# A change to a kernel

A Trainium2 kernel in raw Bass. Each change is traced through the code before it is run; then its result is given, and at the end why.

## The inputs

From the reference program:

~~~python
D_MODEL = 1024
BATCH = 1
SEQ = 256
DEPTH = 2
GRID_W = 64
CTX_LEN = 256
EPS = 1e-6
ROPE_BASE = 10000.0
QBLK = 128
HEAD_DIM = 64
SWA_HEADS = 4
SWA_KV_HEADS = 2
WINDOW = 128
DIFF_HEADS = 4
DIFF_QK_DIM = 32
DIFF_V_DIM = 64
MLA_HEADS = 4
MLA_Q_RANK = 192
MLA_KV_RANK = 128
MLA_NOPE = 64
MLA_ROPE = 32
MLA_V = 64
GDN_HEADS = 4
GDN_DK = 64
GDN_DV = 64
GDN_CONV = 5
GDN_CHUNK = 64
GDN_QKV = 2 * GDN_HEADS * GDN_DK + GDN_HEADS * GDN_DV
N_EXPERTS = 64
N_GROUPS = 8
TOPK_GROUPS = 4
TOP_K = 6
EXPERT_FF = 256
SHARED_FF = 256
ROUTED_SCALE = 2.5
MOE_BLOCK = 128
IN_SPLITS = (
    SWA_HEADS * HEAD_DIM,
    SWA_KV_HEADS * HEAD_DIM,
    SWA_KV_HEADS * HEAD_DIM,
    DIFF_HEADS * 2 * DIFF_QK_DIM,
    DIFF_HEADS * 2 * DIFF_QK_DIM,
    DIFF_HEADS * DIFF_V_DIM,
    MLA_Q_RANK,
    MLA_KV_RANK,
    MLA_ROPE,
    GDN_QKV,
    GDN_HEADS * GDN_DV,
    GDN_HEADS,
    GDN_HEADS,
    GDN_HEADS,
    GDN_HEADS,
)
IN_WIDTH = sum(IN_SPLITS)
~~~

The reference program's inputs, by name, type and shape:

~~~text
x: float32 [1, 256, 1024]
c: float32 [1, 1024]
ctx: float32 [1, 256, 1024]
c_ctx: float32 [1024]
w_ada: float32 [2, 1024, 6144]
b_ada: float32 [2, 6144]
norm1_g: float32 [2, 1024]
norm2_g: float32 [2, 1024]
w_in: float32 [2, 1024, 2672]
w_out: float32 [2, 1024, 1024]
swa_sinks: float32 [2, 4]
diff_lq1: float32 [2, 32]
diff_lk1: float32 [2, 32]
diff_lq2: float32 [2, 32]
diff_lk2: float32 [2, 32]
diff_norm_g: float32 [2, 64]
mla_q_norm_g: float32 [2, 192]
mla_kv_norm_g: float32 [2, 128]
mla_w_uq: float32 [2, 192, 384]
mla_w_ukv: float32 [2, 128, 512]
gdn_conv_w: float32 [2, 5, 768]
gdn_a_log_f: float32 [2, 4]
gdn_a_log_b: float32 [2, 4]
gdn_dt_bias_f: float32 [2, 4]
gdn_dt_bias_b: float32 [2, 4]
gdn_norm_g: float32 [2, 64]
moe_w_router: float32 [2, 1024, 64]
moe_bias: float32 [2, 64]
moe_w_gate: float32 [2, 64, 1024, 256]
moe_w_up: float32 [2, 64, 1024, 256]
moe_w_down: float32 [2, 64, 256, 1024]
shared_w_gate: float32 [2, 1024, 256]
shared_w_up: float32 [2, 1024, 256]
shared_w_down: float32 [2, 256, 1024]
final_norm_g: float32 [1024]
~~~

## The kernel

This version passes the check below. Parts that the changes do not touch are left out, as marked.

~~~python
from contextlib import ExitStack
import math
import numpy as np
import concourse.bass as bass
from concourse import mybir
from concourse.alu_op_type import AluOpType as ALU
ACT = mybir.ActivationFunctionType
AX = mybir.AxisListType
F32 = mybir.dt.float32
I32 = mybir.dt.int32
P = 128
D, KD = 1024, 1024 // P
# ... lines 13 to 22 left out
HALF = CAP // 2
# ... lines 24 to 71 left out
    same = r // 16 == q // 16
# ... lines 73 to 99 left out
PHASE = {'lam': 'mod', 'rope': 'proj', 'lat': 'proj', 'tr': 'turn', 'up': 'turn', 'tm': 'turn', 'kf': 'turn', 'pad': 'turn',
         'dif': 'att', 'conv': 'gdn', 'gate': 'gdn', 'qk': 'gdn', 'gt': 'gdn', 'gq': 'gdn', 'gc': 'gdn',
# ... lines 102 to 141 left out
def build(nc, io, out, known):
    with ExitStack() as ctx:
        st = Steps(nc, ctx, known)
        done, after = st.done, st.after
# ... lines 146 to 164 left out
        bank = [ctx.enter_context(nc.psum_tensor(f'bank{b}', [P, 512], F32)) for b in range(8)]
        def C(name):
            return cst[:, CO[name][0]:CO[name][1]]
# ... lines 168 to 178 left out
        ident, ones = C('ident'), C('ones')
# ... lines 180 to 187 left out
        DZ, at = area(0, NT, 272)
        GP, at_gdn = area(at, 6, 520)
        x_rows, _ = area(at_gdn, NT, D)
        AV, at = area(at_gdn, NT, 128)
        BV, at = area(at, NT, 256)
# ... lines 193 to 202 left out
        QAT, at = area(at_qa, 2, T)
        KAT, at = area(at, T)
        RW, _ = area(at + T, 2, 768)
        RWH, _ = area(at + T, 4, 384)
        DQT, at = area(at, 2, T)
# ... lines 208 to 210 left out
        DKT, at = area(at, 2, T)
        CV, _ = area(at, 6, T)
        PX = [PX3[:, q] for q in range(3)] + [area(at + 512, 512)[0]] + [ring[:, 2 * SLOT + 2048 + 512 * q:2 * SLOT + 2560 + 512 * q] for q in range(4)]
        CQT, at = area(at, 2, T, parts=96)
        CKT, at = area(at, T)
        KV, at = area(at, NT, 512)
        at_kf = at
        KF, at = area(at_kf, NT * 4, 96)
        PXT, _ = area(at_kf, 4, 512)
        SM, at = area(at, 512)
        NEGM, at = area(at, NT, 16)
        SUMS, at = area(at, NT, 16)
        RINV, at = area(at, NT, 16)
        ESINK, at = area(at, NT, 4)
        SST, at = area(at, NT, 4)
        GT, _ = area(NT * 272, NT, 768)
        at = at_gdn + 6 * T
        GQ, at = area(at, NT, 512, parts=64)
        GK, at = area(at, NT, 512, parts=64)
        at_w = at + 8 * NT * 8
        GA, at = area(ARENA - 256, NT, 8)
        GG, at = area(at, NT, 8)
        GB, at = area(at, NT, 8)
        GC, at = area(at, NT, 8)
        GN, at = area(at, NT, 8)
        GW, _ = area(at, NT * 8)
        GD, at = area(at, NT, 8)
        EG, at = area(at, NT, 8)
        EKD, at = area(at, NT, 8)
# ... lines 240 to 245 left out
        for n in ('r', 'x0', 'x2'):
            for w in W:
                w[n] = blocks.pop()
        for n in (('cum', 'att'), ('dec', 'kd'), ('b', 'bt'), ('z', 'n'), ('b2', 'b2t'), ('b4', 'b4t'), ('b8', 'm'), ('mt', 'm2t'),
                  ('imt', 'attt'), ('qg', 'qgt'), ('kdec', 'wt'), ('vnew', 'u'), ('s0', 's1'), ('s2', 'stmp')):
# ... lines 251 to 254 left out
        WK, at = area(0, NT, 6)
        WS, at = area(at, NT)
        VT, at = (arena[0:NE, at:at + T], at + T)
        LST, at = (arena[0:NE, at:at + T], at + T)
        LEFT, at = area(at, 1)
        COLS = NE * (T // CAP + 1)
        KEYS, at = area(at, NE, parts=NE)
        PERM, at = area(at, NE, parts=NE)
        RANKC, at = area(at, 8, parts=NE)
        MASK, at = area(at, NT, NE)
        EID, at = area(at, NE, parts=1, dt=I32)
        CODI, at = (arena[:, at:at + COLS].bitcast(I32), at + COLS)
        TOKI, at = (arena[:, at:at + COLS].bitcast(I32), at + COLS)
        cix, at = (arena[:, at:at + 3].bitcast(I32), at + 3)
        tix, at = (arena[:, at:at + 3].bitcast(I32), at + 3)
        at_sh = at
        HR, _ = area(at_sh, NT, D)
        xg, at = area(at, 3, D)
        SH1, _ = area(at + 2 * T, 2, T)
        SH2, _ = area(at + 4 * T, 2, T)
        xgT, at = area(at, 2, D)
        sg, at = area(at, 2, FF)
        hh, at = area(at, 2, FF)
        hhT, at = area(at, 2, FF)
        extra_at, fifth_at = ARENA - SLOT, ARENA - 2 * SLOT
        assert at <= fifth_at, (at, fifth_at)
        rstd2_s, at = area(fifth_at, T)
        rstd2_t, at = area(at, T)
        LG, at = area(at, NT, 64)
        CH, at = area(at, NT, 64)
        TOP8, at = area(at, NT * 8, 8)
        GSC, at = area(at, NT, 8)
        GT8, at = area(at, NT, 8)
        GIX, at = area(at, NT, 8, dt=I32)
        GIF, at = area(at, NT, 8)
        GMK, at = area(at, NT, 8)
        OHG, at = area(at, NT * 4, 8)
        E8, at = area(at, NT, 8)
        EIX, at = area(at, NT, 8, dt=I32)
        EIF, at = area(at, NT, 8)
        OH, at = area(at, NT * 6, 64)
        OH2, at = area(at, NT * 6, 64)
        VC, at = area(at, NT, 64)
        SCORES, at = area(at, T)
        SHIFT, at = area(at, 2)
# ... lines 300 to 303 left out
        rows_at, at = area(at_sh, 12, D)
# ... lines 305 to 361 left out
        def piece_views(dst, to, src, at_, n, i):
            a, b = dst[:, i, to:to + n], src[:, at_:at_ + n]
            if dst is PA and to == 0:
# ... lines 365 to 391 left out
        def _(sp):
            def load_chunk(l, kind, j):
# ... lines 394 to 396 left out
                elif before:
                    sp.wait_ge(*freed(*before))
                elif l > 0 and (kind, j) != ('in', 3):
                    sp.wait_ge(*after('PE', 'comb.turn', l - 1, SLOT_OF[l, kind, j] + 1))
                elif l > 0:
# ... lines 402 to 447 left out
            def load_unit(l, u):
# ... lines 449 to 451 left out
                for m, r in enumerate(unit):
# ... lines 453 to 461 left out
                    elif n == 4:
                        sp.wait_ge(*after('DVE', 'rt.wts', l))
                    elif n > 0:
# ... lines 465 to 494 left out
                    sp.wait_ge(m_sem(l, 'down_done'), NE * rounds + n_units)
        SCAN = {
            'rb': [('Pool', 'scan.cum')], 'kk': [], 'qk': [],
            'bt': [('DVE', 'scan.b')], 'attt': [('DVE', 'scan.att')],
            'b2': [('ACT', 'scan.bt')], 'b2t': [('ACT', 'scan.bt')],
            'z1': [('DVE', 'scan.b2'), ('DVE', 'scan.z')],
            'b4': [('ACT', 'scan.b2t'), ('DVE', 'scan.b2')], 'b4t': [('ACT', 'scan.b2t')],
            'z2': [('ACT', 'scan.b4'), ('DVE', 'scan.z1')], 'b8': [('ACT', 'scan.b4t')],
            'z3': [('ACT', 'scan.b8'), ('DVE', 'scan.z2')],
            'm': [('DVE', 'scan.z3'), ('Pool', 'scan.n')], 'mt': [('DVE', 'scan.z3')],
            'x0': [('Pool', 'scan.rk')],
            'm2t': [('ACT', 'scan.m'), ('ACT', 'scan.mt')],
            'x2': [('ACT', 'scan.x0'), ('DVE', 'scan.m2t')],
            'u': [('DVE', 'scan.x2'), ('DVE', 'scan.imt')], 'wt': [('DVE', 'scan.x2')],
            'qgt': [('Pool', 'scan.qg')],
            'ws0': [('ACT', 'scan.wt')], 'sn0': [('DVE', 'scan.v0'), ('Pool', 'scan.kdec')],
            'ws1': [('ACT', 'scan.wt'), ('DVE', 'scan.s0')], 'sn1': [('DVE', 'scan.v1')],
            'o': [('DVE', 'scan.v1'), ('ACT', 'scan.attt'), ('ACT', 'scan.qgt')]}
        TAKEN = {n: [('DVE', 'scan.' + n)] for n in ('b2', 'z1', 'z2', 'z3', 'm2t', 'x2', 'u')}
        TAKEN |= {n: [('ACT', 'scan.' + n)] for n in ('attt', 'b2t', 'b4', 'b4t', 'b8', 'm', 'x0', 'wt', 'qgt')}
        TAKEN |= {'rb': [('DVE', 'scan.dd')], 'kk': [('DVE', 'scan.kk')], 'qk': [('DVE', 'scan.att')],
# ... lines 516 to 521 stand in the diff
        def half_of(k, d):
            return k if d == 0 else 1 - k
        def state(w, n):
            return w[f's{n % 3}']
        def in_turn(first, body, ahead):
            order = [(0, name) for name in first]
            for s in range(4):
                for name in body:
                    if name[-1] != '+':
                        order.append((s, name))
                    elif s < 3:
                        order.append((s + 1, name[:-1]))
            assert sorted(order) == sorted((s, name) for s in range(4) for name in ahead)
            return order
        PE_SCAN = in_turn(('rb', 'kk', 'qk', 'bt', 'b2', 'b2t', 'z1', 'b4', 'b4t', 'attt'),
                          ('z2', 'b8', 'rb+', 'z3', 'kk+', 'm', 'mt', 'qk+', 'x0', 'm2t', 'bt+', 'x2', 'b2+', 'u', 'wt', 'b2t+', 'qgt',
                           'ws0', 'z1+', 'sn0', 'b4+', 'ws1', 'b4t+', 'sn1', 'o', 'attt+'), list(SCAN))
        def scan_order(l, d):
            return [(s, name) for s, name in PE_SCAN if not skip_scan(l, s, d, name)]
        def scan_bank(l, s, d, name):
            return 4 * d + scan_order(l, d).index((s, name)) % 4
        def scan_free(l, s, d, name):
            order = scan_order(l, d)
            at = order.index((s, name))
            if at >= 4:
                a, b = order[at - 4]
                if b == 'o':
                    return [('ACT' if a % 2 == 0 else 'DVE', 'scan.o', l, a, d)]
                return [(e, n, l, a, d) for e, n in TAKEN[b]]
            return [('DVE', 'gc.out', l)]
        DVE_SCAN = in_turn(('dd', 'big', 'kk', 'kb', 'b', 'z', 'att', 'b2', 'z1'),
                           ('z2', 'dd+', 'big+', 'z3', 'kk+', 'kb+', 'b+', 'imt', 'att+', 'm2t', 'z+', 'x2', 'b2+', 'u', 'v0', 'sdec0', 'z1+',
                            's0', 'v1', 'sdec1', 's1', 'o'),
                           ('dd', 'big', 'kk', 'kb', 'b', 'z', 'att', 'b2', 'z1', 'z2', 'z3', 'imt', 'm2t', 'x2', 'u', 'v0', 'sdec0', 's0',
                            'v1', 'sdec1', 's1', 'o'))
        ACT_SCAN = in_turn(('dec', 'bt', 'b2t', 'b4', 'b4t', 'attt'),
                           ('b8', 'dec+', 'm', 'mt', 'x0', 'bt+', 'wt', 'b2t+', 'qgt', 'b4+', 'b4t+', 'o', 'attt+'),
                           ('dec', 'bt', 'b2t', 'b4', 'b4t', 'attt', 'b8', 'm', 'mt', 'x0', 'wt', 'qgt', 'o'))
        POOL_SCAN = in_turn(('cum', 'rv', 'rk', 'n', 'qg', 'kdec'),
                            ('cum+', 'n+', 'rv+', 'rk+', 'qg+', 'kdec+'), ('cum', 'rv', 'rk', 'n', 'qg', 'kdec'))
        def first_visit(i, d):
            return next((s, 1 - d) for s in range(4) if scan_tile(s, 1 - d) == i)
        def moe_walk(l, first, rows, out, inner):
            n = len(moe_units(l))
            rows(0, 0)
            first(0, 0)
            rows(1, 1)
# ... lines 569 to 588 left out
        def attention_map(i, m):
            keys = slice(0, T) if i < NLAT else slice(SEQ, T)
            q = slice(P * i, P * i + P)
# ... lines 592 to 610 left out
        SCALED_BY = ('DVE', 'Pool', 'DVE', 'Pool', 'DVE', 'Pool', 'DVE', 'Pool')
# ... lines 612 to 622 left out
        def _(pe):
            def mm(o, a, b, first=True, last=True):
                return pe.matmul(o, a, b, start=first, stop=last)
            def tr(o, a):
                return pe.transpose(o, a, ident[0:a.shape[0], 0:a.shape[0]])
            def wait(*step):
                pe.wait_ge(*after(*step))
# ... lines 630 to 637 left out
            def modulate(j, b):
                pe.wait_ge(*loaded(0, 'ada', j))
                w = kview(chunk(0, 'ada', j), 768)
                for half in range(2):
                    for k in range(KD):
                        rows4 = slice(32 * (k % 4), 32 * (k % 4) + 32)
                        last = mm(bank[b + half][rows4, 0:384], SC[:, k, :], w[:, k, 384 * half:384 * half + 384], k < 4, k >= 4)
                last.then_inc(*done('PE', 'mod.chunk', 0, j))
            def turn_modulation(j):
                wait('DVE', 'mod.rows', 0, j)
                for m in range(6):
                    q = 2 * (6 * j + m)
                    last = mm(bank[7][:, q:q + 2], RW[:, j % 2, P * m:P * m + P], C('fold'))
                last.then_inc(*done('PE', 'mod.turn', 0, j))
            def modulate_half(k):
# ... lines 653 to 657 left out
                for q in range(KD):
                    rows4 = slice(32 * (q % 4), 32 * (q % 4) + 32)
                    last = mm(bank[4][rows4, 0:384], SC[:, q, :], w[:, q, :], q < 4, q >= 4)
                last.then_inc(*done('PE', 'mod.half', lw, j, h))
            def turn_half(k):
                lw, j, h = LATE[k]
                wait('ACT', 'mod.rows', lw, j, h)
                for m in range(3):
                    q = 112 * lw + 2 * (6 * j + 3 * h + m)
                    last = mm(bank[6][:, q:q + 2], RWH[:, k % 4, P * m:P * m + P], C('fold'))
# ... lines 668 to 678 left out
            for l in range(DEPTH):
# ... lines 680 to 704 left out
                for u in range(UNITS):
# ... lines 706 to 717 left out
                    else:
                        pi, i = divmod(u - 6, NT)
                        j, a, _, _ = PIECES[pi]
                        if i == 0:
                            pe.wait_ge(*loaded(l, 'in', j))
                            width = 368 if j == 2 else 768
                            w = kview(chunk(l, 'in', j)[:, 0:KD * width], width)
# ... lines 725 to 777 left out
                for k, (src, _, r, _) in enumerate(TM):
# ... lines 779 to 784 left out
                    if k == 4:
                        wait('Pool', 'kf.rope', l)
# ... lines 787 to 825 left out
                wait('DVE', 'att.y', l, tiles(l) - 1, 1)
                wait('DVE', 'gate.g', l)
                for d in range(2):
                    mm(bank[0][:, 0:32].rearrange("p (i n) -> p i n", n=8)[:, :, 4 * d:4 * d + 4], C('le' if d == 0 else 'ge'),
                       GG[:, :, 4 * d:4 * d + 4])
                for c in range(2):
                    a = slice(64 * c, 64 * c + 64)
                    last = mm(bank[4 * c][:, 32:64].rearrange("p (i n) -> p i n", n=8), ones[a, :], GG[a, :, :])
                last.then_inc(*done('PE', 'gc.unit', l))
                wait('Pool', 'kf.norm', l)
# ... lines 836 to 842 left out
                for s, name in PE_SCAN:
                    if (s, name) == (0, 'kk'):
# ... lines 845 to 848 left out
                    for d in range(2):
# ... lines 850 to 857 left out
                        if name == 'ws0':
                            wait('DVE', 'scan.s1', l, s - 1, d)
                        for h in range(4):
                            for c in range(2):
                                a, b = slice(64 * c, 64 * c + 64), slice(64 * h, 64 * h + 64)
                                tok = slice(P * h + 64 * c, P * h + 64 * c + 64)
                                q, k = GQ[:, i, tok], GK[:, i, tok]
                                if name == 'rb':
                                    if h == 0:
                                        last = mm(o[a, 0:256], ones[a, 0:64], w['cum'][a])
                                elif name in ('bt', 'attt', 'qgt'):
                                    last = mm(o[a, b], w[{'bt': 'b', 'attt': 'att', 'qgt': 'qg'}[name]][a, b], C('own')[a])
                                elif name == 'u':
                                    last = mm(o[a, b], w['imt'][a, b], w['x2'][a, P * h:P * h + 64])
                                elif name == 'wt':
                                    last = mm(o[a, b], w['x2'][a, P * h + 64:P * h + P], w['imt'][a, b])
                                elif name in ('ws0', 'ws1'):
                                    n = int(name[-1])
                                    if c == half_of(n, d):
                                        last = mm(o[a, b], w['wt'][a, b], state(w, 2 * s + n)[a, b])
                                elif name == 'o':
                                    n = half_of(c, d)
                                    if s > 0 or n > 0:
                                        mm(o[a, b], w['qgt'][a, b], state(w, 2 * s + n)[a, b], True, False)
                                    last = mm(o[a, b], w['attt'][a, b], w['vnew'][a, b], s == 0 and n == 0, True)
                                elif name in ('sn0', 'sn1'):
# ... lines 884 to 897 stand in the diff
                stay_busy(scan_bank(l, 3, 0, 'sn0'), 9 if l == 0 else 7)
                wait('DVE', 'gdn.end', l)
                wait('DVE', 'dif.gain', l)
                for c in range(KD):
                    if c >= 4:
                        wait(evac_engine(c), 'yt.out', l, c - 4)
                    for i in range(tiles(l)):
# ... lines 905 to 920 left out
                for k in range(KD):
                    wait('ACT', 'norm2.amp', l, k)
                    strip = slice(64 * (k % 2), 64 * (k % 2) + 64)
                    last = mm(bank[4][strip, 0:n_tok], w[:, k, :], hT[:, k, 0:n_tok], k < 2, k >= KD - 2)
                last.then_inc(*done('PE', 'rt.products', l))
                for k in range(KD):
                    strip = slice(64 * (k % 2), 64 * (k % 2) + 64)
# ... lines 928 to 931 left out
                for i in range(tiles(l)):
                    last = mm(bank[0][:, NE * i:NE * i + NE], SCORES[:, P * i:P * i + P], C('own'))
                last.then_inc(*done('PE', 'rt.logits', l, tiles(l) - 1))
# ... lines 935 to 977 left out
                mm(bank[0][0:1, 0:NE], C('index')[0:NE], PERM).then_inc(*done('PE', 'rt.ids', l))
# ... lines 979 to 1003 left out
                def strips(unit):
                    return [(slice(0, P), 0)] if len(unit) == 1 else [(slice(HALF * m, HALF * m + HALF), m) for m in range(2)]
# ... lines 1006 to 1048 left out
                for u in range(1, n_units + 1):
                    if u < n_units:
                        up(u, u % 2, units[u], first_load[u])
                    if u == 1:
                        wait('DVE', 'rt.list', l, CAP // 8 - 1)
                        for h, q in ((0, 0), (0, 1), (1, 0), (1, 1)):
                            at, to = HALF * q + 32 * h, HALF * h + 32 * q
                            last = mm(bank[7][to:to + 32, 0:full], LST[:, at:at + 32], PERM[:, 0:full])
# ... lines 1057 to 1084 left out
                def tile_squares_sum(i):
                    name, to = ('fin', 0) if latent(l) else ('norm1', l + 1)
                    wait('ACT', name + '.sq', to, i)
                    for c in range(KD):
                        last = mm(bank[2][:, P * i:P * i + P], ones, SQ[:, i, P * c:P * c + P], c == 0, c == KD - 1)
                    last.then_inc(*done('PE', name + '.sum', to, i))
                stay_busy(0, 20)
                wait('Pool', 'xg.diag', l)
                for i in range(tiles(l)):
# ... lines 1094 to 1096 left out
                    for c in range(KD):
                        o, d = bank[comb_bank(i, c)][:, P * (c % 4):P * (c % 4) + P], slice(P * c, P * c + P)
# ... lines 1099 to 1106 left out
                wait('DVE', 'comb.x', l, tiles(l) - 1, KD - 1)
# ... lines 1108 to 1115 left out
        def _(dve):
            def wait(*step):
                dve.wait_ge(*after(*step))
# ... lines 1119 to 1154 left out
            dve.tensor_copy(cols[0][:], bank[0][:, 0:118]).then_inc(*done('DVE', 'start.cols', 0, 0))
            for c in range(1, KD, 2):
                wait('PE', 'start.x', 0, c)
                dve.tensor_copy(xT[:, c], bank[(c + 1) % 8][:]).then_inc(*done('DVE', 'start.x', 0, c))
            for l in range(DEPTH):
# ... lines 1160 to 1180 left out
                def scaled(lw, c, g):
                    q = slice(SEQ * g, SEQ * g + SEQ)
                    stt(hT[:, c, q], xT[:, c, q], mod_views(lw)[1][:, 0, c, g:g + 1], rstd_t[:, q]).then_inc(*done('DVE', 'norm1.scale', lw, c, g))
                def scaled_half(lw, g):
                    q = slice(SEQ * g, SEQ * g + SEQ)
# ... lines 1186 to 1197 left out
                wait('Pool', 'pad.zero', l)
# ... lines 1199 to 1210 left out
                for u in range(1, UNITS, 2):
                    if u >= 6:
                        pi, i = divmod(u - 6, NT)
                        wait('PE', 'proj.unit', l, pi, i)
                        for dst, to, at_, n in piece_parts(l, pi, i):
                            last = dve.tensor_copy(*piece_views(dst, to, bank[u % 4], at_, n, i))
# ... lines 1217 to 1225 left out
                    if u == 15:
                        wait('ACT', 'proj.out', l, 6)
                        wait('DVE', 'proj.out', l, 7)
                        rope(l, 'rope.a', PA[:, 0:2, :].rearrange("p i (h n) -> p i h n", n=64), 6, 64, C('cos_a'), C('sin_a'),
                             tA[:, 0:768], tB[:, 0:768])
                    if u == 17:
# ... lines 1232 to 1234 left out
                        rope(l, 'rope.b', PB[:, 0:2, :].rearrange("p i (h n) -> p i h n", n=32), 16, 32, C('cos_b'), C('sin_b'),
# ... lines 1236 to 1239 left out
                        dve.tensor_copy(GT[:, n // 2, 512:768], bank[7][:, 0:256]).then_inc(*done('DVE', 'gt.out', l, n))
                if l == 0:
                    wait('PE', 'start.cols', 1)
                    dve.tensor_copy(cols[1][:], bank[6][:, 384:502]).then_inc(*done('DVE', 'start.cols', 0, 1))
# ... lines 1244 to 1254 left out
                rope(l, 'rope.k', CC[:, 0:2, 320:352].rearrange("p i (h n) -> p i h n", n=32), 1, 32, C('cos_b'), C('sin_b'),
# ... lines 1256 to 1266 left out
                for v in range(1, 8, 2):
# ... lines 1268 to 1271 left out
                    if v == 1:
                        wait('ACT', 'up.out', l, 0)
                        wait('DVE', 'up.out', l, 1)
                        rope(l, 'rope.q', QM[:, 0:2, :].rearrange("p i (h n) -> p i h n", n=96)[:, :, :, 64:96], 4, 32, C('cos_b'),
                             C('sin_b'), SM[:, 0:256], SM[:, 256:512])
                for k in range(1, len(TM), 2):
                    _, dst, r, f = TM[k]
                    wait('PE', 'tm.unit', l, k)
                    if k == 1:
                        wait('Pool', 'kf.rope', l)
# ... lines 1282 to 1291 left out
                for step in range(pairs + 4):
                    for u in (2 * step, 2 * step + 1):
# ... lines 1294 to 1300 left out
                            dve.tensor_reduce(NEGM[:, i, m:m + 1], src, AX.X, ALU.max, negate=True).then_inc(*done('DVE', 'att.max', l, u))
                        else:
                            if i < NLAT:
                                if u >= 16:
                                    wait('PE', 'att.pt', l, turn_no(u - 8))
                                dve.tensor_tensor_reduce(out=PX[u % 8], in0=src, in1=C('swa')[:, T * i:T * i + T], scale=1.0, scalar=-3e38,
# ... lines 1307 to 1309 left out
                                dve.tensor_reduce(RINV[:, i, m:m + 1], src, AX.X, ALU.max).then_inc(*done('DVE', 'att.rowmax', l, u))
# ... lines 1311 to 1319 left out
                            dve.tensor_copy(PXT[:, t % 4, 0:n], bank[4 + t % 2][:, 0:n]).then_inc(*done('DVE', 'att.pt', l, t))
# ... lines 1321 to 1334 left out
                        tt(GA, ga, per_tile(b[:, 652:660]), ALU.add).then_inc(*done('DVE', 'gate.a', l))
                        wait('DVE', 'gate.a', l)
                        dve.tensor_scalar(GN, GA, -1.0, None, ALU.mult).then_inc(*done('DVE', 'gate.n', l))
# ... lines 1338 to 1341 left out
                        dve.tensor_scalar(GB, GB, 1.0, None, ALU.add).then_inc(*done('DVE', 'gate.b1', l))
# ... lines 1343 to 1348 left out
                        stt(GG, GA, -1.0, per_tile(NEXP)).then_inc(*done('DVE', 'gate.g', l))
                        wait('DVE', 'gate.beta', l)
                        dve.tensor_scalar(GN, GB, -1.0, None, ALU.mult).then_inc(*done('DVE', 'gate.nb', l))
                        wait('ACT', 'lam.exp', l)
                        stt(lamt[:, 4:5], lamt[:, 3:4], -lam_init, lamt[:, 2:3], ALU.add, ALU.subtract).then_inc(*done('DVE', 'lam.neg', l))
                        dve.tensor_scalar(b[:, 320:384], b[:, 320:384], 1.0 - lam_init, None, ALU.mult).then_inc(*done('DVE', 'lam.gain', l))
                    if step in (8, 9):
                        a = slice(16 * (step - 8), 16 * (step - 8) + 16)
                        wait('ACT', 'qk.sq', l, 2 * (step - 8) + 1)
                        dve.tensor_reduce(GW[:, a], QSQ[:, a, :], AX.X, ALU.add).then_inc(*done('DVE', 'qk.ss', l, step - 8))
                    if step == 11:
                        wait('ACT', 'qk.root', l)
                        dve.reciprocal(GW, GW).then_inc(*done('DVE', 'qk.rstd', l))
                        wait('DVE', 'qk.rstd', l)
                        gw3 = GW.rearrange("p (i h) -> p i h", h=8)
                        dve.tensor_scalar(gw3[:, :, 0:4], gw3[:, :, 0:4], 64 ** -0.5, None, ALU.mult).then_inc(*done('DVE', 'qk.qscale', l))
# ... lines 1365 to 1390 left out
                    dve.tensor_reduce(GNS[:, 0:4 * nt], DSQ[:, 0:4 * nt, :], AX.X, ALU.add).then_inc(*done('DVE', 'dif.ss', l))
# ... lines 1392 to 1401 left out
                dve.tensor_copy(GC, bank[0][:, 0:32].rearrange("p (i n) -> p i n", n=8)).then_inc(*done('DVE', 'gc.out', l))
                wait('DVE', 'gc.out', l)
                wait('Pool', 'kf.norm', l)
# ... lines 1405 to 1410 left out
                    dve.tensor_copy(GK[:, n // 2, :], bank[turn_bank(n)][0:64, :]).then_inc(*done('DVE', 'gq.out', l, n))
                heads = lambda v: v.rearrange("p (h n) -> p h n", h=4)
                for s, name in DVE_SCAN:
# ... lines 1414 to 1417 left out
                    for d in range(2):
# ... lines 1419 to 1427 left out
                        if name == 'dd':
                            wait('PE', 'scan.rb', l, s, d)
                            wait('DVE', 'gc.out', l)
                            if s > 0 and not skip_scan(l, s - 1, d, 'attt'):
                                wait('PE', 'scan.attt', l, s - 1, d)
                            last = tt(heads(w['att']), heads(o('rb')[:, 0:256]), bcast(GC[:, i, 4 * d:4 * d + 4], *over), ALU.subtract)
                        elif name == 'big':
                            wait('DVE', 'scan.dd', l, s, d)
                            if s > 0:
                                wait('DVE', 'scan.kk', l, s - 1, d)
                            last = tt(heads(w['dec']), heads(w['att']), C('big_f' if d == 0 else 'big_b').unsqueeze(1).broadcast_to(over), ALU.add)
                        elif name == 'kk':
                            wait('ACT', 'scan.dec', l, s, d)
                            wait('PE', 'scan.kk', l, s, d)
                            if s > 0:
                                wait('Pool', 'scan.n', l, s - 1, d)
                                wait('DVE', 'scan.b', l, s - 1, d)
                            last = tt(w['kd'], o('kk')[:, 0:256], w['dec'])
                        elif name == 'kb':
                            wait('DVE', 'scan.kk', l, s, d)
                            wait('DVE', 'gate.nb', l)
                            last = tt(heads(w['kd']), heads(w['kd']), bcast(GN[:, i, 4 * d:4 * d + 4], *over))
                        elif name == 'b':
                            wait('DVE', 'scan.kb', l, s, d)
                            last = tt(heads(w['b']), heads(w['kd']), C('in_f' if d == 0 else 'in_b').unsqueeze(1).broadcast_to(over))
                        elif name == 'att':
                            wait('PE', 'scan.qk', l, s, d)
# ... lines 1455 to 1462 left out
                        elif name == 'x2':
                            wait('PE', 'scan.x2', l, s, d)
# ... lines 1465 to 1508 left out
                dve.tensor_reduce(GNS[:, 0:4 * nt], GSQ[:, 0:4 * nt, :], AX.X, ALU.add).then_inc(*done('DVE', 'gout.ss', l))
# ... lines 1510 to 1521 left out
                    dve.tensor_copy(YT[:, c, 0:n_tok], bank[c % 4][:, 0:n_tok]).then_inc(*done('DVE', 'yt.out', l, c))
# ... lines 1523 to 1533 left out
                dve.tensor_copy(SHIFT, bank[5][:, 0:2]).then_inc(*done('DVE', 'rt.scaled', l))
# ... lines 1535 to 1603 left out
                tt(OH2[:, 0:6 * nt], OH[:, 0:6 * nt], bcast(C('codes')[:, 0:6 * nt], P, 6 * nt, NE)).then_inc(*done('DVE', 'rt.coded', l))
# ... lines 1605 to 1620 left out
                dve.tensor_scalar(PERM, C('experts')[0:NE], RANKC[:, 2:3], None, ALU.is_equal).then_inc(*done('DVE', 'rt.perm', l))
# ... lines 1622 to 1652 left out
                wait('Pool', 'xg.wprod', l)
# ... lines 1654 to 1662 left out
                def rows_half(e, r):
# ... lines 1664 to 1668 left out
                    if isinstance(e, int) and e == 2:
                        wait('PE', 'rt.rest', l)
                        codes_of(slice(0, full), bank[7][:, 0:full], 'rt.code2', 'rt.tok2')
# ... lines 1672 to 1712 left out
                def add_rows(i):
                    wait('PE', 'comb.turn', l, i)
                    q, g = slice(P * i, P * i + P), i // NLAT
# ... lines 1716 to 1734 left out
        def _(act):
            def wait(*step):
                act.wait_ge(*after(*step))
# ... lines 1738 to 1741 left out
            eps, one = C('eps'), C('ones')[:, 0:1]
# ... lines 1743 to 1748 left out
            def tile_squares(l, i):
                name, to = ('fin', 0) if latent(l) else ('norm1', l + 1)
                wait('DVE', 'comb.x', l, i, KD - 1)
                func(SQ[:, i, :].rearrange("p (c t) -> p c t", t=P), xT[:, :, P * i:P * i + P], ACT.Square).then_inc(*done('ACT', name + '.sq', to, i))
            def half_root(l, g):
                wait('PE', 'norm1.sum', l, 2 * g + 1)
                q = slice(SEQ * g, SEQ * g + SEQ)
                func(rstd_s[:, q], bank[2][:, q], ACT.Sqrt, bias=eps, scale=1.0 / D).then_inc(*done('ACT', 'norm1.root', l, g))
            wait('DVE', 'start.cols', 0, 0)
            wait('Pool', 'start.cond', 0)
# ... lines 1759 to 1762 left out
            for l in range(DEPTH):
# ... lines 1764 to 1774 left out
                for n in range(2 * KD):
                    c, g = divmod(n, 2) if l == 0 else (n % KD, n // KD)
                    wait('DVE', 'norm1.scale', l, c, g)
                    q = slice(SEQ * g, SEQ * g + SEQ)
# ... lines 1779 to 1781 left out
                wait('Pool', 'pad.zero', l)
                wait('DVE', 'norm1.scale', l, KD - 1, 1)
                for u in range(UNITS):
                    if u % 2 == 0:
                        if u >= 6:
                            pi, i = divmod(u - 6, NT)
                            wait('PE', 'proj.unit', l, pi, i)
                            for dst, to, at_, n in piece_parts(l, pi, i):
                                last = copy_out(*piece_views(dst, to, bank[u % 4], at_, n, i))
# ... lines 1791 to 1832 left out
                for k in range(0, len(TM), 2):
                    _, dst, r, f = TM[k]
                    wait('PE', 'tm.unit', l, k)
                    if k == 0:
                        wait('Pool', 'kf.rope', l)
                    copy_out(dst[0:r], bank[(6 + k) % 8][0:r, :], f).then_inc(*done('ACT', 'tm.out', l, k))
                pairs = 8 * nt
                wait('Pool', 'kf.rope', l)
                for step in range(pairs + 2):
# ... lines 1842 to 1848 left out
                    for u in (2 * step, 2 * step + 1):
# ... lines 1850 to 1856 left out
                        elif u == 0:
# ... lines 1858 to 1871 left out
                    if step in (0, 1, 3, 8):
                        n = (0, 1, 3, 8).index(step)
                        wait('DVE', 'gt.out', l, 7)
                        func(QSQ[:, 8 * n:8 * n + 8, :].rearrange("p h n -> p (h n)"), GT[:, n, 0:512], ACT.Square).then_inc(*done('ACT', 'qk.sq', l, n))
                    if step == 10:
                        wait('DVE', 'qk.ss', l, 1)
                        func(GW, GW, ACT.Sqrt, bias=eps).then_inc(*done('ACT', 'qk.root', l))
# ... lines 1879 to 1890 left out
                for s, name in ACT_SCAN:
                    if (s, name) == (1, 'bt'):
# ... lines 1893 to 1895 left out
                    if (s, name) == (3, 'dec'):
                        wait('DVE', 'dif.ss', l)
                        func(GNS[:, 0:4 * nt], GNS[:, 0:4 * nt], ACT.Sqrt, bias=eps, scale=1.0 / 64).then_inc(*done('ACT', 'dif.root', l))
                    for d in range(2):
                        i, w = scan_tile(s, d), W[d]
                        if name in ('attt', 'qgt', 'o') and skip_scan(l, s, d, name) or name == 'o' and s % 2:
                            continue
                        o = lambda x: bank[scan_bank(l, s, d, x)]
                        if name == 'dec':
                            wait('DVE', 'scan.big', l, s, d)
                            last = func(w['dec'], w['dec'], ACT.Exp, scale=-1.0)
                        elif name == 'o':
# ... lines 1908 to 1925 left out
                for c in range(KD):
                    wait('DVE', 'out.x', l, c, 0)
                    func(NSQ[:, c, 0:n_tok], xT[:, c, 0:n_tok], ACT.Square).then_inc(*done('ACT', 'norm2.sq', l, c))
                    for g in streams:
                        q = slice(SEQ * g, SEQ * g + SEQ)
# ... lines 1931 to 1934 left out
                def shift(c):
                    wait(SCALED_BY[c], 'norm2.scale', l, c)
                    for g in streams:
                        q = slice(SEQ * g, SEQ * g + SEQ)
# ... lines 1939 to 2018 left out
        def _(pool):
            def wait(*step):
                pool.wait_ge(*after(*step))
# ... lines 2022 to 2034 left out
            pool.memset(cond[:], 0.0).then_inc(*done('Pool', 'start.cond', 0))
            pool.memset(GP, 0.0).then_inc(*done('Pool', 'pad.zero', 0))
# ... lines 2037 to 2040 left out
            for l in range(DEPTH):
                n_tok = P * tiles(l)
                if l > 0:
                    wait('DVE', 'comb.x', l - 1, NT - 1, KD - 1)
                    pool.memset(GP, 0.0).then_inc(*done('Pool', 'pad.zero', l))
# ... lines 2046 to 2049 left out
                pool.tensor_copy(KF[:, :, 0:64], KV.rearrange("p i (h n) -> p (i h) n", n=128)[:, :, 0:64]).then_inc(*done('Pool', 'kf.own', l))
                pool.tensor_copy(kf[:, :, :, 64:96], CC[:, :, 320:352].unsqueeze(2).broadcast_to((P, NT, 4, 32))
                                 ).then_inc(*done('Pool', 'kf.rope', l))
                wait('DVE', 'qk.qscale', l)
                qk = GT[:, :, 0:512].rearrange("p i (h n) -> p i h n", n=64)
                tt(qk, qk, GW.rearrange("p (i h) -> p i h", h=8).unsqueeze(3).broadcast_to((P, NT, 8, 64))).then_inc(*done('Pool', 'kf.norm', l))
                wait('Pool', 'kf.norm', l)
                wait('DVE', 'gate.nb', l)
                heads = lambda v: v.rearrange("p (h n) -> p h n", h=4)
                for s, name in POOL_SCAN:
                    for d in range(2):
                        i, w = scan_tile(s, d), W[d]
                        step = ('Pool', 'scan.' + name, l, s, d)
# ... lines 2063 to 2067 left out
                        if name == 'cum':
                            if s > 0:
                                wait('PE', 'scan.rb', l, s - 1, d)
                            elif d == 0:
                                wait('PE', 'gc.unit', l)
                            last = tt(heads(w['cum']), C('le_c' if d == 0 else 'ge_c').unsqueeze(1).broadcast_to((P, 4, 64)),
                                      GG[:, i, 4 * d:4 * d + 4].unsqueeze(2).broadcast_to((P, 4, 64)))
                        elif name == 'rv':
                            if s > 0:
                                wait('PE', 'scan.x0', l, s - 1, d)
                            elif d == 0:
                                wait('ACT', 'gc.ekd', l)
                                tt(BEG, GB, EG).then_inc(*done('Pool', 'scan.beg', l))
                            last = tt(r[:, :, 0:64], v, four(GB[:, i, 4 * d:4 * d + 4]))
                        elif name == 'rk':
                            wait('Pool', 'scan.beg', l)
                            last = tt(r[:, :, 64:128], k, four(BEG[:, i, 4 * d:4 * d + 4]))
                        elif name == 'n':
                            wait('DVE', 'scan.kb', l, s, d)
                            if s > 0:
                                wait('PE', 'scan.mt', l, s - 1, d)
                            last = tt(heads(w['n']), heads(w['kd']), C('off_f' if d == 0 else 'off_b').unsqueeze(1).broadcast_to((P, 4, 64)))
                        elif name == 'qg':
                            if s > 0 and not skip_scan(l, s - 1, d, 'qgt'):
                                wait('PE', 'scan.qgt', l, s - 1, d)
                            last = tt(w['qg'].rearrange("p (h n) -> p h n", h=4), q, four(EG[:, i, 4 * d:4 * d + 4]))
                        elif name == 'kdec':
                            if s > 0:
                                wait('PE', 'scan.sn1', l, s - 1, d)
                            last = tt(w['kdec'].rearrange("p (h n) -> p h n", h=4), k, four(EKD[:, i, 4 * d:4 * d + 4]))
                        last.then_inc(*done(*step))
                if l > 0:
                    wait('PE', 'out.unit', l, KD - 1)
                    pool.memset(xg[:, 2], 0.0).then_inc(*done('Pool', 'xg.zero', l))
                wait('DVE', 'norm2.rstd', l)
                wait('PE', 'rt.products', l)
                for c in range(KD):
                    if SCALED_BY[c] == 'Pool':
                        tt(hT[:, c, 0:n_tok], hT[:, c, 0:n_tok], rstd2_t[:, 0:n_tok]).then_inc(*done('Pool', 'norm2.scale', l, c))
# ... lines 2107 to 2109 left out
                last.then_inc(*done('Pool', 'xg.wprod', l))
                wait('DMA', 'h2row0.out', l, tiles(l) - 2)
                wait('DMA', 'h2row1.out', l, tiles(l) - 1)
                if l > 0:
                    wait('Pool', 'xg.zero', l)
                wait('DVE', 'rt.tok', l)
                last_token, last_code = pool.to_reg(n_tok - 1), pool.to_reg(CODES - 1)
                def column(e):
                    return bass.ds(e, 1) if not isinstance(e, int) else slice(e, e + 1)
# ... lines 2119 to 2157 left out
                tt(DG[:, 0:tiles(l)], ident.unsqueeze(1).unsqueeze(1).broadcast_to((P, tiles(l), 2, P)),
                   WK[:, 0:tiles(l), 4:6].unsqueeze(3).broadcast_to((P, tiles(l), 2, P))).then_inc(*done('Pool', 'xg.diag', l))
# ... lines 2160 to 2185 left out
~~~

## The check

Each version is built for the chip and then run in the instruction-level simulator with its race detector on. The run must end, and the outputs must be finite and agree with the reference within bounds. A version can fail by a data race, a semaphore race, a deadlock, NaN or inf, wrong values, a read of memory that it has not written, or a refusal by the build. The simulator fills memory that was never written with NaN and refuses most reads of bytes that still belong to an earlier tile.

## Change 1, to the kernel above

~~~diff
--- before.py
+++ after.py
@@ -516,6 +516,8 @@
                   'bt': [('ACT', 'scan.bt'), ('DVE', 'scan.z')], 'mt': [('ACT', 'scan.mt'), ('DVE', 'scan.imt')],
                   'ws0': [('DVE', 'scan.v0')], 'ws1': [('DVE', 'scan.v1')], 'sn0': [('DVE', 'scan.s0')], 'sn1': [('DVE', 'scan.s1')],
                   'o': [('DVE', 'scan.o'), ('ACT', 'scan.o')]}
+        IN_BLOCKS = {'b2': ('bt', 'b'), 'b2t': ('b', 'bt'), 'z1': ('b2', 'z'), 'b4': ('b2t', 'b2'), 'b4t': ('b2', 'b2t'),
+                     'z2': ('b4', 'z'), 'b8': ('b4t', 'b4'), 'z3': ('b8', 'z')}
         def skip_scan(l, s, d, name):
             unread = scan_tile(s, d) >= tiles(l)
             return ((name == 'ws0' and s == 0) or (name in ('qgt', 'qk', 'att', 'attt', 'o') and unread) or (name == 'sn1' and s == 3))
@@ -884,14 +886,25 @@
                                     n = half_of(int(name[-1]), d)
                                     t = slice(64 * n, 64 * n + 64)
                                     last = mm(o[a, b], w['kdec'][t, b], w['vnew'][t, b])
-                                elif name in ('x0', 'x2'):
-                                    x, y = {'x0': ('z', 'r'), 'x2': ('m2t', 'x0')}[name]
-                                    last = mm(o[a, P * h:P * h + P], w[x][a, b], w[y][a, P * h:P * h + P])
+                                elif name == 'x2':
+                                    last = mm(o[a, P * h:P * h + P], w['m2t'][a, b], w['x0'][a, P * h:P * h + P])
+                                elif name in IN_BLOCKS:
+                                    x, y = IN_BLOCKS[name]
+                                    for g in range(0, 64, 32):
+                                        ag, bg = slice(64 * c + g, 64 * c + g + 32), slice(64 * h + g, 64 * h + g + 32)
+                                        last = mm(o[ag, bg], w[x][ag, bg], w[y][ag, bg])
+                                elif name in ('m', 'x0'):
+                                    width, y = (64, 'n') if name == 'm' else (P, 'r')
+                                    for g in range(0, 64, 32):
+                                        ag, bg = slice(64 * c + g, 64 * c + g + 32), slice(64 * h + g, 64 * h + g + 32)
+                                        to = slice(width * h, width * h + width)
+                                        last = mm(o[ag, to], w['z'][ag, bg], w[y][ag, to])
+                                elif name == 'mt':
+                                    for g in range(0, 64, 32):
+                                        ag, bg = slice(64 * c + g, 64 * c + g + 32), slice(64 * h + g, 64 * h + g + 32)
+                                        last = mm(o[a, bg], w['n'][ag, b], w['z'][ag, bg])
                                 else:
-                                    x, y = {'kk': (k, k), 'qk': (q, k), 'b2': ('bt', 'b'), 'b2t': ('b', 'bt'),
-                                            'z1': ('b2', 'z'), 'b4': ('b2t', 'b2'), 'b4t': ('b2', 'b2t'), 'z2': ('b4', 'z'),
-                                            'b8': ('b4t', 'b4'), 'z3': ('b8', 'z'), 'm': ('z', 'n'), 'mt': ('n', 'z'),
-                                            'm2t': ('m', 'mt')}[name]
+                                    x, y = {'kk': (k, k), 'qk': (q, k), 'm2t': ('m', 'mt')}[name]
                                     x, y = (v if not isinstance(v, str) else w[v][a, b] for v in (x, y))
                                     last = mm(o[a, b], x, y)
                         last.then_inc(*done('PE', 'scan.' + name, l, s, d))
~~~

### Trace

1. The diff in order.
   - Hunk 1 adds the dict `IN_BLOCKS`: operand pairs for `b2`, `b2t`, `z1`, `b4`, `b4t`, `z2`, `b8`, `z3`.
   - Hunk 2a: `x2` keeps its 64-row form, with names written out.
   - Hunk 2b: names in `IN_BLOCKS` become two 32x32 products per (h, c), at rows `ag` and columns `bg`.
   - Hunk 2c: `m` and `x0` become two products with K=32, M=32 and N=64 or 128.
   - Hunk 2d: `mt` becomes two products with K=32, M=64, N=32.
   - Hunk 2e: `kk`, `qk`, `m2t` keep the old form.
   - No wait, semaphore or bank assignment changes.

2. Operand pairs against the removed table. Old `b2` was `('bt','b')`, `b2t` `('b','bt')`, `z1` `('b2','z')`, `b4` `('b2t','b2')`, `b4t` `('b2','b2t')`, `z2` `('b4','z')`, `b8` `('b4t','b4')`, `z3` `('b8','z')`. The new dict has the same eight. `x0` was `('z','r')`, `m` `('z','n')`, `mt` `('n','z')`, `x2` `('m2t','x0')`; all are kept. Nothing is swapped.

3. Is the algebra still right? `b` is `kd` times the `in_f`/`in_b` mask, and the only printed mask line is `same = r // 16 == q // 16`. The chain b, b2, b4, b8 gives powers up to 15, which suits 16-row blocks, and `m` with `m2t` closes four such blocks in 64 rows. The mask construction itself is left out. Under that reading every 16-block lies inside a 32-block, so `b`, its powers and true `z` vanish outside the 32-blocks, and a 32-row contraction loses only zeros.

4. Indices, first trip h=0, c=0: g=0 gives `ag` 0:32, `bg` 0:32; g=32 gives 32:64 and 32:64. Middle trip h=2, c=1, g=0: `ag` 64:96, `bg` 128:160. Last trip h=3, c=1, g=32: `ag` 96:128, `bg` 224:256. For `x0`, `to` ends at 512, exactly one bank; for `m` it ends at 256. All stay inside the operands.

5. `m` at c=0, g=32: `z[32:64, bg]` transposed times `n[32:64, to]` writes rows 32:64. With `z` block diagonal, only k in 32:64 contributes, so this is complete. `x0` follows the same sum over `r`. `mt` at g=32: `n[32:64, b]` transposed times `z[32:64, bg]` writes all 64 rows and the second 32 columns; contributions from k in 0:32 would need off-diagonal `z`, which is truly zero. All three sums are right.

6. What stands in the off-diagonal 32-blocks of PSUM? `IN_BLOCKS` products leave them unwritten, e.g. `o[0:32, 32:64]`. If the evacuations copy all 256 columns (those lines are left out), they take old bytes. With l=0, d=0, `b2` is order index 4, so it sits in bank 0, where `rb` wrote `o[a, 0:256]` for both halves. These bytes are written and finite. Later occupants of the rotating banks also leave written bytes, since `first_mm` clears bits and not data.

7. Can those bytes reach a result? Printed PE readers of `b2`, `b2t`, `b4`, `b4t`, `b8` all use `[ag, bg]`. Readers of `z` are `z1` to `z3`, `m`, `x0` and `mt`, again `[ag, bg]`. `m`, `mt` and `x0` have their outputs fully written: `m` covers both row halves by all columns, `mt` all rows by both column halves. So `m2t`, `x2`, `u` and `wt` see no stale value through printed PE lines. There is no feedback from the junk to itself through a product, so no growth to inf follows.

8. Do the flags interfere? Each product uses `start=True, stop=True`. The second `mt` product clears bits over its bank and quadrants, but the first result's data stays, and nothing accumulates onto it. The values survive in issue order.

9. Waits. `scan_free` still guards each bank on its earlier occupant's evacuation, and `last.then_inc` is still attached to the final product of the step: h=3, c=1, g=32. The Trainium skill's tensor engine page says matmuls complete in program order, so one increment on the last covers the added ones. SBUF operands shrink to subsets of the guarded ones.

10. Legality. K=32 operands start at 0, 32, 64 or 96, and both operands share `ag`. The skill's tensor engine page lists all four starts as tile rows. Outputs start at the same four for `[ag, ...]` and at 0 or 64 for `mt`. Nothing here is off the stated grid.

11. Row tiles and PSUM. The array now runs 32-row tiles. For `IN_BLOCKS`, `m` and `x0`, rows 0:32 write quadrant 0, 32:64 quadrant 1, 64:96 quadrant 2, 96:128 quadrant 3. Each row tile has its own quadrant, so neighbours on the queue do not meet in one bank × quadrant.

12. `mt` is different: `last = mm(o[a, bg], w['n'][ag, b], w['z'][ag, bg])`. At h=0, c=0, g=0 the row tile is 0:32 and the output is partitions 0:64, columns 0:32. The next instruction, g=32, has row tile 32:64 and output partitions 0:64, columns 32:64, same bank. Two different row tiles write quadrants 0 and 1 of one bank back to back. The skill's PSUM page says this raises `PSUM_COLLISION` when the two overlap, even at disjoint columns, with the error seen at four or more columns; here there are 32. No semaphore stands between g=0 and g=32. Ordered completion does not help, because different row groups run concurrently. The pattern repeats at c=1 in quadrants 2 and 3, for every h, s and d.

13. Did the old code have this pattern? Old `mt` used rows `a` into partitions `a`: tile 0 to quadrants 0 and 1, tile 64 to quadrants 2 and 3. `sn0`, `sn1` read one `t` for both output halves, hence one row tile. `gc.unit`, whose two row halves both write 128 partitions, places them in `bank[4 * c]`, two banks. The printed scan code kept row tiles apart; only the new `mt` breaks that.

14. Weighing. Algebra, indices, waits and stale blocks close under step 3's mask reading. The remaining fault is the bank conflict in `mt`, present on each scan step. It is expected to be reported as a PSUM conflict before any value is compared; the doubt is whether the simulator's detector covers two writes of the same engine. If it does not, the values should come out right and the version passes.

Verdict before the run: it fails with a data race (chance of passing: 42 in 100).

### Result

The version failed with a data race.

~~~text
PsumBankConflict: PSUM bank conflict (core 0): PE WRITE(bank0) and the earlier PE WRITE(bank0) both use PSUM bank 0, partitions 0-31, and nothing orders them: the earlier instruction is PE instruction #1488 and engine PE is only synchronized with PE instructions through #1439. PSUM collision: two Tensor Engine matmuls from different row tiles (stationary operands at SBUF partitions 0 and 32, tiling mode 32x64) write the same PSUM bank quadrant (partitions 0-63 and 0-63) without ordering. The PE array runs different row tiles of one tiling mode concurrently; on trn2 this is NRT error 1004 (PSUM_COLLISION) at 4 or more fp32 columns per matmul and silently wrong sums at 1-2 columns.
Prior Instruction I-4702 :  PE Matmult wait:S[DVE_scan_0]>=25 out=[dt.float32@bank0_set:[[512, 64], [1, 32]]] in=[dt.float32@arena_set+20336:[[21296, 32], [1, 32]], dt.float32@arena_set+20592:[[21296, 32], [1, 64]]] start_tensor_calc=True stop_tensor_calc=True tile_size=(32, 64) tile_position=(0, 0) 
Current Instruction I-4703 :  PE Matmult out=[dt.float32@bank0_set+32:[[512, 64], [1, 32]]] in=[dt.float32@arena_set+701840:[[21296, 32], [1, 32]], dt.float32@arena_set+702064:[[21296, 32], [1, 64]]] start_tensor_calc=True stop_tensor_calc=True tile_size=(32, 64) tile_position=(32, 0) 
~~~

## Trying a fix

Step 12 found it: I-4702 and I-4703 are `mt` at g=0 and g=32, tile positions (0, 0) and (32, 0), both in `bank0`. One row tile per output quadrant is needed without reading off-diagonal `z`; transposing the finished `m` supplies that, given a wait on its evacuation.

~~~diff
--- before.py
+++ after.py
@@ -502,5 +502,5 @@
             'z2': [('ACT', 'scan.b4'), ('DVE', 'scan.z1')], 'b8': [('ACT', 'scan.b4t')],
             'z3': [('ACT', 'scan.b8'), ('DVE', 'scan.z2')],
-            'm': [('DVE', 'scan.z3'), ('Pool', 'scan.n')], 'mt': [('DVE', 'scan.z3')],
+            'm': [('DVE', 'scan.z3'), ('Pool', 'scan.n')], 'mt': [('ACT', 'scan.m')],
             'x0': [('Pool', 'scan.rk')],
             'm2t': [('ACT', 'scan.m'), ('ACT', 'scan.mt')],
@@ -901,7 +901,5 @@
                                         last = mm(o[ag, to], w['z'][ag, bg], w[y][ag, to])
                                 elif name == 'mt':
-                                    for g in range(0, 64, 32):
-                                        ag, bg = slice(64 * c + g, 64 * c + g + 32), slice(64 * h + g, 64 * h + g + 32)
-                                        last = mm(o[a, bg], w['n'][ag, b], w['z'][ag, bg])
+                                    last = mm(o[a, b], w['m'][a, b], C('own')[a])
                                 else:
                                     x, y = {'kk': (k, k), 'qk': (q, k), 'm2t': ('m', 'mt')}[name]
~~~

`mt` equals the transpose of `m`, and rows 0:64 and 64:128 now write separate quadrant pairs. `ACT_SCAN` evacuates `m` before `mt`, so the new wait should not deadlock; `m2t` still reads `m` later. The left-out ACT line for `m` is likely a plain copy; a scale there would spoil values. The remaining doubt is stale blocks in the left-out evacuations of `z` and the powers. Chance of passing: 80 in 100.

The patched version passed the check.

The run bears out the transpose and its wait; the patched version was not run on a chip. It cures the fault, as one 64-row tile now fills each quadrant pair. One row tile per quadrant was not strictly needed, as the try says: the message faults two unordered writes to one bank quadrant, so an ordering wait between them or a second bank would also have kept them apart. `mt` gives up its 32-row split and its freedom to run during the evacuation of `m`. The plain copy and harmless stale blocks were guesses at left-out lines, and the pass agrees. Pool's `n` still waits for `scan.mt`, though among the printed products `m` alone reads `n`.

## Why change 1 failed

The deciding rule stands in the message and on the Trainium skill's PSUM page: two row tiles of one tiling mode may not write one bank quadrant unordered, disjoint columns or not. A chip would likely be harmed, since the page reports error 1004 measured at 4 or more fp32 columns; this kernel was not run on one.

The trace in hindsight. The forecast was right. Step 12 decided it, and step 13 correctly found why the old `mt` was safe. The doubt in step 14, whether the detector covers two writes of one engine, is settled by the message: it does. Steps 3, 6 and 7 rested in part on left-out mask and evacuation lines. The failing run does not test them, but the patched version keeps the `IN_BLOCKS`, `m` and `x0` products and passed.

To carry over. When a matmul's contraction is split into smaller row groups, compare each piece's stationary start partition with its output partitions: pieces from different row tiles of one tiling mode must not write the same PSUM bank quadrant without ordering, even at disjoint columns.
